# A change to a kernel

A Trainium2 kernel in raw Bass for eight cores. Each change is traced through the code before it is run; then its result is given, and at the end why.

## The inputs

From the reference program:

~~~python
D_MODEL = 2048
BATCH = 1
SEQ = 512
DEPTH = 1
CHUNK = 64
MIX_WIDTH = D_MODEL
HG_HEADS = 8
HG_HEAD_DIM = 128
HG_WIDTH = HG_HEADS * HG_HEAD_DIM
ATT_HEADS = 8
ATT_HEAD_DIM = 128
ATT_WIDTH = ATT_HEADS * ATT_HEAD_DIM
LEFT_CHUNKS = 8
BAND = (LEFT_CHUNKS + 1) * CHUNK
REL_CLIP = 128
D_FF = 5632
CONV_WIDTH = 3
PLE_DIM = 256
EPS = 1e-6
IN_SPLITS = (HG_WIDTH, HG_WIDTH, HG_WIDTH, HG_WIDTH, ATT_WIDTH, ATT_WIDTH, ATT_WIDTH)
IN_COLS = sum(IN_SPLITS)
kernel_name = "hybrid_hgrn2_chunkattn_convffn_ple"
_drawn_inputs = setup_inputs
def setup_inputs(seed: int = 0) -> dict:
    key = jax.random.key(seed)
    ks = jax.random.split(key, 20)
    f32 = jnp.float32
    nrm = lambda k, shape, s: jax.random.normal(k, shape, f32) * s
    return {
        "x": nrm(ks[0], (BATCH, SEQ, D_MODEL), 1.0),
        "p": nrm(ks[1], (DEPTH, BATCH, SEQ, PLE_DIM), 1.0),
        "norm_mix": 1.0 + nrm(ks[2], (DEPTH, D_MODEL), 0.02),
        "w_in": nrm(ks[3], (DEPTH, D_MODEL, IN_COLS), D_MODEL ** -0.5),
        "lb_logits": nrm(ks[4], (DEPTH + 1, HG_WIDTH), 0.5),
        "hg_norm": 1.0 + nrm(ks[5], (DEPTH, HG_HEAD_DIM), 0.02),
        "rel_bias": nrm(ks[6], (DEPTH, ATT_HEADS, 2 * REL_CLIP + 1), 0.5),
        "w_out": nrm(ks[7], (DEPTH, MIX_WIDTH, D_MODEL), MIX_WIDTH ** -0.5),
        "norm_ffn": 1.0 + nrm(ks[8], (DEPTH, D_MODEL), 0.02),
        "w_up": nrm(ks[9], (DEPTH, D_MODEL, 2 * D_FF), D_MODEL ** -0.5),
        "conv_w": nrm(ks[10], (DEPTH, CONV_WIDTH, 2 * D_FF), CONV_WIDTH ** -0.5),
        "conv_b": nrm(ks[11], (DEPTH, 2 * D_FF), 0.02),
        "w_down": nrm(ks[12], (DEPTH, D_FF, D_MODEL), D_FF ** -0.5),
        "norm_ple": 1.0 + nrm(ks[13], (DEPTH, D_MODEL), 0.02),
        "w_ple_gate": nrm(ks[14], (DEPTH, D_MODEL, D_MODEL), D_MODEL ** -0.5),
        "w_ple_proj": nrm(ks[15], (DEPTH, PLE_DIM, D_MODEL), PLE_DIM ** -0.5),
        "final_norm": 1.0 + nrm(ks[16], (D_MODEL,), 0.02),
    }
def setup_inputs(seed=0):
    import zlib
    import numpy as np
    out = dict(_drawn_inputs(seed))
    spreads = {}
    factors = {'norm_mix': 4.549,
     'hg_norm': 5.919,
     'norm_ffn': 12.469,
     'conv_b': 12.382,
     'norm_ple': 200.0,
     'final_norm': 24.528,
     'p': 8.0,
     'w_ple_gate': 8.0,
     'w_ple_proj': 8.0}
    for name, (base, spread) in spreads.items():
        noise = np.random.default_rng([zlib.crc32(name.encode()), seed]).standard_normal(out[name].shape)
        drawn = base * np.exp(spread * noise) if base else spread * noise
        out[name] = __import__('jax').numpy.asarray(drawn.astype(out[name].dtype))
    for name, factor in factors.items():
        out[name] = (out[name] * factor).astype(out[name].dtype)
    return out
~~~

## The kernel

This version passes the check below. Parts that the changes do not touch are left out, as marked.

~~~python
from contextlib import ExitStack
import concourse.bass as bass
from concourse import mybir
F32 = mybir.dt.float32
F32R = mybir.dt.float32r
U32 = mybir.dt.uint32
ALU = mybir.AluOpType
ACT = mybir.ActivationFunctionType
AX = mybir.AxisListType
CORES = 8
P = 128
S = 512
D = 2048
KT = D // P
HEADS = 8
# ... lines 16 to 18 left out
ST = S // P
HIST = S - P
Q0 = P - T
FFT = 5632 // P
PK = 2
EPS = 1e-6
# ... lines 25 to 33 stand in the diff
NEXT = [12, 0, 1, 4, 5, 2, 6, 7, 3, 8, 9, 10, 11]
EARLY = 3
UW = 2048
HW = UW // 2
NSPLIT = 4
AHEAD = NSPLIT - 1
DC = D // S
UC = FFT // 4
# ... lines 42 to 49 stand in the diff
assert not _own
for _kind, _count, _halves in [
        ("V", 4, 8),
        ("O", DC, KT // 2),
        ("U", 2 * UC, KT // 2),
        ("D", DC, FFT // 2),
        ("G", DC, KT // 2)]:
    for _c in range(_count):
        OF += [(_kind, _c, _k) for _k in range(_halves)]
        if (_kind, _c) == ("D", 0):
            OF += [("E", _e, _k) for _e in range(DC) for _k in range(PK // 2)]
FIRST, LAST = {}, {}
for _n, (_kind, _c, _) in enumerate(OF):
    FIRST.setdefault((_kind, _c), _n)
    LAST[_kind, _c] = _n
HALVES = len(OF)
SHARED = FIRST["E", 0]
MIXER = FIRST["O", 0]
def step_after(n, us):
    left = us
    while left > 0:
        n += 1
        left -= 5.2 if OF[n][0] in "KFV" else 1.4
    return n
OWN_TURNS = [(kind, step_after(LAST[kind, c], 1.0), c) for kind, c in OWN_PARTS]
RQ_AT = OWN_PARTS.index(("RQ", 0))
AQ_T = [at for kind, at, _ in OWN_TURNS if kind == "AQ"]
SC_AT, PT_AT = [], []
for _h in range(HEADS):
    SC_AT.append(max([LAST["K", _h] + 2, AQ_T[_h // GH] + 1] + [x + 2 for x in SC_AT[-1:]]))
    PT_AT.append(max([step_after(SC_AT[-1], 3.5)] + [x + 1 for x in PT_AT[-1:]]))
LEVEL_AT = [LAST["F", 3] + 2, LAST["F", 7] + 2]
HIST_AT = [LEVEL_AT[0] + LEVELS + 1, LEVEL_AT[1] + LEVELS]
LB_AT = LAST["K", 0] + 10
REC_AT = [LAST["V", 0] + 2, LAST["V", 1] + 2]
ATT_AT = [LAST["V", 2] + 2, LAST["V", 3] + 2]
H_SQUARED = [LAST["O", DC - 1] + 4, LAST["D", DC - 1] + 1]
H_TURN = {}
for _r, _kind in enumerate("OD"):
    for _c in range(DC):
        H_TURN[LAST[_kind, _c] + (3 if _c < DC - 1 else 2)] = (_r, _c)
assert LEVEL_AT[0] + LEVELS <= LEVEL_AT[1] and LEVEL_AT[1] + LEVELS <= REC_AT[0]
LOW_DVE = 3 * HW // 4
def level_offset(m):
    return 1024 - 1024 // m
def odd_blocks(ap, m):
    return ap.rearrange("p (b two m) -> p b two m", two=2, m=m)[:, :, 1, :]
def build(nc, xT, x_own, gains, w_all, lb_logits, hg_gain, bias_rows, halo_flag, conv, pT, masks, eye,
          gain_rows, outT):
    with ExitStack() as ctx:
        def sem(name):
            return ctx.enter_context(nc.semaphore(name))
        cursor = [(nc.sbuf_base + 63) // 64 * 64]
        def put(name, shape, dt=F32):
            size = 4
            for d in shape[1:]:
                size *= d
            off = cursor[0]
            cursor[0] += (size + 31) // 32 * 32
            return nc.alloc_sbuf_tensor_at(name, shape, dt, offset=off)
        ring = [put(f"ring{i}", [P, UW]) for i in range(RING)]
        w_hi = [put(f"w_hi{i}", [P, HW], F32R) for i in range(NSPLIT)]
        w_lo = [put(f"w_lo{i}", [P, HW], F32R) for i in range(NSPLIT)]
# ... lines 113 to 116 left out
        ones = put("ones", [P, P])
# ... lines 118 to 132 left out
        rstd = put("rstd", [P, S])
# ... lines 134 to 136 left out
        assert cursor[0] <= window_end
        cursor[0] = window_end
        p_own = put("p_own", [P, PK, OWN])
        y = put("y", [P, KT, T])
# ... lines 141 to 148 stand in the diff
        inter = put("inter", [P, HEADS, ST - 1, T])
        intra = [put(f"intra{g}", [P, GH, P]) for g in range(2)]
        head_at = cursor[0]
# ... lines 152 to 195 left out
        xs = put("xs", [P, KT, S])
# ... lines 197 to 215 left out
        assert cursor[0] <= xs_end
# ... lines 217 to 219 left out
        assert cursor[0] <= xs_end
        cursor[0] = xs_end
        a_at = cursor[0]
        a_hi = put("a_hi", [P, KT, S], F32R)
        a_lo = put("a_lo", [P, KT, S], F32R)
        a_end = cursor[0]
        for i in range(QUARTERS):
            cursor[0] = a_at + i % 2 * (a_end - a_at) // 2 + i // 2 * 4 * UW
            ring.append(put(f"ring{RING + i}", [P, UW]))
        ring += [middle] + early
        cursor[0] = a_end
# ... lines 231 to 237 stand in the diff
        const_in = sem("const_in")
        h_in = sem("h_in")
        row_in = sem("row_in")
# ... lines 241 to 248 stand in the diff
        hi_ready = sem("hi_ready")
        lo_ready = sem("lo_ready")
        lo_pool = sem("lo_pool")
        half_done = sem("half_done")
        tile_read = sem("tile_read")
# ... lines 254 to 265 left out
        pt_copied = sem("pt_copied")
# ... lines 267 to 315 left out
        slot_of, load_of, before = [], [], []
        last_in = {}
        for u in range(HALVES // 2):
# ... lines 319 to 325 left out
            before.append(last_in.get(i))
            load_of.append(1 if i not in last_in else load_of[last_in[i]] + 1)
# ... lines 328 to 341 stand in the diff
        @block.sync
        def _(sp):
            def load_x(i):
# ... lines 345 to 359 stand in the diff
                    if 2 * before[u] >= SHARED:
                        sp.wait_ge(lo_pool, 2 * before[u] + 2 - SHARED)
                elif slot_of[u] >= RING + QUARTERS:
                    sp.wait_ge(y_ready, 2)
                elif u >= RING:
                    sp.wait_ge(half_done, FIRST["V", 3] + 2 * ((slot_of[u] - RING) // 2) + 2)
                if u == HALVES // 2 - 1:
                    load_half(2 * u)
                    load_half(2 * u + 1)
                else:
                    sp.dma_start(ring[slot_of[u]][:], w_all[u]).then_inc(unit_in[slot_of[u]], 16)
            for i in range(DC):
                cols = slice(S * i, S * i + S)
                sp.wait_ge(*((res_act, i + 1) if i < 2 else (res_dve, i - 1)))
                sp.dma_start(outT[:, cols], h[0:OWN, cols]).then_inc(stored, 16)
            sp.wait_ge(stored, 16 * DC)
        @block.gpsimd
# ... lines 377 to 389 stand in the diff
                at = 4 * j
                pool.wait_ge(taps_ready, j + 1)
                nc.gpsimd.tensor_tensor(t1, t1, t0, ALU.add)
                nc.gpsimd.tensor_tensor(t2, t2, conv_c[:, at:at + 4, 3:4].to_broadcast([P, 4, OWN]),
                                        ALU.add).then_inc(pool_steps, 1)
                pool.wait_ge(pool_steps, j + 1)
                nc.gpsimd.tensor_tensor(t2, t2, t1, ALU.add).then_inc(conv_ready, 1)
                if half:
# ... lines 398 to 401 left out
                    nc.gpsimd.tensor_tensor(f_tmp[:], silu[:], t2, ALU.mult).then_inc(f_ready, 1)
                    pool.wait_ge(fh_ready, c + 1)
                    nc.gpsimd.tensor_tensor(f_both[:, 4 * c:4 * c + 4, OWN:], f_tmp[:],
                                            f_both[:, 4 * c:4 * c + 4, 0:OWN].bitcast(F32), ALU.subtract).then_inc(fl_ready, 1)
            for n in range(SHARED, HALVES + 4):
                if n == FIRST["G", 1]:
                    pool.wait_ge(row_in, 16)
                    pool.wait_ge(half_done, LAST["D", DC - 1] + 1)
# ... lines 410 to 412 left out
                for c in range(DC - 1):
                    if n == LAST["G", c] + 12:
                        cols = slice(S * c, S * c + S)
# ... lines 416 to 419 left out
                        nc.gpsimd.tensor_tensor(out_row[c][0:OWN, :], h[0:OWN, cols], row_gain(c),
                                                ALU.mult).then_inc(row_applied, 1)
                if n < HALVES:
                    pool.wait_ge(hi_ready, n + 1)
                    nc.gpsimd.tensor_tensor(w_lo[n % NSPLIT][:, LOW_DVE:], raw(n)[:, LOW_DVE:],
                                            w_hi[n % NSPLIT][:, LOW_DVE:].bitcast(F32), ALU.subtract).then_inc(lo_pool, 1)
        @block.scalar
        def _(act):
            def high(n):
                act.wait_ge(*landed(n))
# ... lines 430 to 440 stand in the diff
                    act.wait_ge(rstd_ready, 1)
                if i >= 2:
                    act.wait_ge(own_turned, i - 1)
                nc.scalar.activation(own_tok[i % 2][0:T, :], bank[2 + i % 2][0:T, :], ACT.Copy,
                                     scale=tok_rstd[0:T, ST:ST + 1]).then_inc(own_copied, 1)
            def take_own(i, kind, c):
                act.wait_ge(own_turned, i + 1)
                src = bank[6 + i % 2][:, 0:GH * T].rearrange("p (h t) -> p h t", t=T)
                if kind == "AQ":
                    inst = nc.scalar.activation(aq[:, GH * c:GH * c + GH, :], src, ACT.Copy)
# ... lines 451 to 461 left out
            def copy_prob(hd):
                act.wait_ge(pt_done, hd + 1)
                nc.scalar.activation(prob_t[:, hd, :, :].rearrange("p j t -> p (j t)"), bank[5][:, 0:ST * T],
                                     ACT.Copy).then_inc(pt_copied, 1)
            def sigmoids(hd):
                act.wait_ge(tile_read, HEADS + hd + 1)
# ... lines 468 to 478 left out
            def copy_hist(g):
                act.wait_ge(hist_done, g + 1)
                for i in range(2):
                    nc.scalar.activation(
                        inter[:, GH * g + 2 * i:GH * g + 2 * i + 2, :, :].rearrange("p h j t -> p (h j t)"),
                        bank[4 + i][:, 0:2 * (ST - 1) * T], ACT.Copy).then_inc(hist_copied, 1)
# ... lines 485 to 491 left out
            def copy_att(c):
                act.wait_ge(mix_done, 2 + c + 1)
                src = bank[4 + c][:, 0:GH * T].rearrange("p (h t) -> p h t", t=T)
                dst = y[:, HEADS + GH * c:HEADS + GH * c + GH, :]
# ... lines 496 to 509 left out
            def stream_high(r, c):
                act.wait_ge(nf_ready, DC * r + c + 1)
                tiles = slice(4 * c, 4 * c + 4)
                dst = n_both[:, tiles, 0:OWN] if r else n_hi[:, tiles, :]
                nc.scalar.activation(dst, n_f[:, tiles, 0:OWN if r else T], ACT.Copy).then_inc(n_high, 1)
            def copy_u(j):
                act.wait_ge(half_done, LAST["U", j] + 1)
# ... lines 517 to 527 left out
            def f_high(c):
                act.wait_ge(f_ready, c + 1)
                nc.scalar.activation(f_both[:, 4 * c:4 * c + 4, 0:OWN], f_tmp[:], ACT.Copy).then_inc(fh_ready, 1)
            def upper_gate(c):
                act.wait_ge(half_done, LAST["G", c] + 1)
                if c >= 2:
                    act.wait_ge(h_ready, 2 * DC + c - 1)
                nc.scalar.activation(g_sig[c % 2][0:OWN, :], bank[4 + c][OWN:2 * OWN, :], ACT.Copy).then_inc(gu_ready, 1)
            def sigmoid_gate(c):
# ... lines 537 to 542 left out
                else:
                    act.wait_ge(half_done, HALVES)
# ... lines 545 to 548 left out
            act.wait_ge(consts, 1)
            nc.scalar.activation(tok_root[:, 0:1], eps[:], ACT.Copy)
            act.wait_ge(gain_in, 16)
            for m in range(KT):
                if m % 2 == 0:
# ... lines 554 to 569 stand in the diff
            act.dma_start(flag[:], halo_flag).then_inc(const_in, 16)
            act.dma_start(mask[:], masks).then_inc(const_in, 16)
# ... lines 572 to 579 stand in the diff
            nc.scalar.activation(tok_root[:, 0:ST], bank[6][:, 0:2 * ST].rearrange("p (j two) -> p j two", two=2)[:, :, 0],
                                 ACT.Sqrt, bias=eps[:], scale=1.0 / D)
            nc.scalar.activation(tok_root[0:T, ST:ST + 1], bank[6][0:T, 2 * ST:2 * ST + 1],
                                 ACT.Sqrt, bias=eps[0:T, :], scale=1.0 / D).then_inc(root_ready, 1)
            for n in range(1, HALVES + 5):
# ... lines 585 to 587 left out
                for i, (kind, _, c) in enumerate(OWN_TURNS):
# ... lines 589 to 595 left out
                if 3 < n < HALVES - AHEAD:
# ... lines 597 to 644 left out
                if n == LAST["O", 1]:
                    nc.scalar.activation(p_hi[:], p_own[:], ACT.Copy).then_inc(ph_ready, 1)
# ... lines 647 to 654 left out
            for c in range(2):
                cols = slice(S * c, S * c + S)
                act.wait_ge(h_factored, 3)
                act.wait_ge(row_applied, c + 1)
                nc.scalar.activation(h[0:OWN, cols], out_row[c][0:OWN, :], ACT.Copy,
                                     scale=h_rstd[0:OWN, 2:3]).then_inc(res_act, 1)
        @block.vector
        def _(dve):
# ... lines 663 to 668 left out
            def low(n):
                dve.wait_ge(hi_ready, n + 1)
# ... lines 671 to 676 stand in the diff
                                               a_hi[:, m, :].bitcast(F32), ALU.mult, ALU.subtract).then_inc(nl_ready, 1)
            def lower_bounds():
# ... lines 679 to 683 left out
                nc.vector.tensor_tensor(lb[:, 1, :], lbl[:, 0, :], lb[:, 0, :], ALU.subtract)
                nc.vector.tensor_tensor(lb[:, 2, :], lbl[:, 1, :], lb[:, 0, :], ALU.subtract).then_inc(lb_step, 1)
                dve.wait_ge(lb_exp, 1)
                step(nc.vector.tensor_tensor(lb[:, 3, :], lb[:, 1, :], lb[:, 2, :], ALU.add))
# ... lines 688 to 690 left out
                step(nc.vector.tensor_tensor(lb[:, 4, :], lb[:, 1, :], lb[:, 3, :], ALU.mult))
                settle()
                step(nc.vector.tensor_scalar(lb[:, 5, :], lb[:, 4, :], -1.0, 1.0, ALU.mult, ALU.add))
                settle()
            def evac_tile(t, dst):
# ... lines 696 to 702 stand in the diff
                evac_tile(hd, k_sb[hd % 2])
            def softmax(hd):
# ... lines 705 to 708 left out
                nc.vector.scalar_tensor_tensor(prob[b][0:T, :], bank[4][0:T, :], float(P) ** -0.5, bias[0:T, hd, :],
                                               ALU.mult, ALU.add).then_inc(sc_read, 1)
# ... lines 711 to 716 left out
                nc.vector.tensor_scalar(prob[b][0:T, :], prob[b][0:T, :], row_inv[0:T, b:b + 1], None,
                                        ALU.mult).then_inc(sc_prob, 1)
# ... lines 719 to 723 left out
            def decays(hd):
# ... lines 725 to 735 left out
                nc.vector.scalar_tensor_tensor(k_hist[g][:, hd % GH, 1:HIST], k_sig[:, 1:HIST], rest,
                                               f_pre[:, 0:HIST - 1], ALU.mult, ALU.mult).then_inc(f_prep, 1)
# ... lines 738 to 780 left out
            def norm_o(g):
# ... lines 782 to 786 left out
                dst = y[:, GH * g:GH * g + GH, :]
                nc.vector.tensor_tensor(dst[:, :, 0:OWN], src[:, :, HALO:T], rs[:, :, HALO:T], ALU.mult)
                nc.vector.tensor_tensor(dst[:, :, OWN:T], src[:, :, 0:HALO], rs[:, :, 0:HALO], ALU.mult).then_inc(y_ready, 1)
            def y_low(i):
                dve.wait_ge(yh_ready, i + 1)
                cols = slice(GH * i, GH * i + GH)
                nc.vector.tensor_tensor(y_lo[:, cols, :], y[:, cols, :], y_hi[:, cols, :].bitcast(F32),
                                        ALU.subtract).then_inc(yl_ready, 1)
            def add_out(c):
# ... lines 796 to 798 left out
                cols = h[0:T, S * c:S * c + S]
                nc.vector.tensor_tensor(cols, cols, bank[c][0:T, :], ALU.add).then_inc(h_ready, 1)
            def add_down(c):
                dve.wait_ge(half_done, LAST["D", c] + 1)
                cols = h[0:OWN, S * c:S * c + S]
# ... lines 804 to 823 left out
            def stream_gain(r, c):
# ... lines 825 to 827 left out
                dst = n_f[:, 4 * c:4 * c + 4, :]
                g = gain[:, r + 1, 4 * c:4 * c + 4].unsqueeze(2)
                if r == 0:
                    nc.vector.tensor_tensor(dst[:, :, 0:HALO], src[:, :, OWN:T], g.to_broadcast([P, 4, HALO]), ALU.mult)
                    nc.vector.tensor_tensor(dst[:, :, HALO:T], src[:, :, 0:OWN], g.to_broadcast([P, 4, OWN]),
                                            ALU.mult).then_inc(nf_ready, 1)
                else:
                    nc.vector.tensor_tensor(dst[:, :, 0:OWN], src, g.to_broadcast([P, 4, OWN]), ALU.mult).then_inc(nf_ready, 1)
            def stream_low(r, c):
                dve.wait_ge(n_high, DC * r + c + 1)
                tiles = slice(4 * c, 4 * c + 4)
                hi, lo = (n_both[:, tiles, 0:OWN], n_both[:, tiles, OWN:]) if r else (n_hi[:, tiles, :], n_lo[:, tiles, :])
                nc.vector.tensor_tensor(lo, n_f[:, tiles, 0:OWN if r else T], hi.bitcast(F32), ALU.subtract).then_inc(n_ready, 1)
            def taps(j):
# ... lines 842 to 846 left out
                for i in range(3):
                    inst = nc.vector.tensor_tensor(tap[half][i][:], u[:, :, i:i + OWN],
                                                   conv_c[:, 4 * j:4 * j + 4, i:i + 1].to_broadcast([P, 4, OWN]), ALU.mult)
                inst.then_inc(taps_ready, 1)
            def sum_gate(c):
                dve.wait_ge(gu_ready, c + 1)
                sig = g_sig[c % 2][0:OWN, :]
                nc.vector.tensor_tensor(sig, sig, bank[4 + c][0:OWN, :], ALU.add).then_inc(gate_summed, 1)
            def apply_gate(c):
                dve.wait_ge(gs_ready, c + 1)
                dve.wait_ge(half_done, LAST["E", c] + 1)
                sig = g_sig[c % 2][0:OWN, :]
                step(nc.vector.tensor_tensor(sig, sig, bank[c][0:OWN, :], ALU.mult))
# ... lines 860 to 887 stand in the diff
            nc.vector.reciprocal(tok_rstd[0:T, ST:ST + 1], tok_root[0:T, ST:ST + 1])
            nc.vector.reciprocal(rstd[:], root[:]).then_inc(rstd_ready, 1)
            dve.wait_ge(rstd_ready, 1)
            for n in range(1, HALVES + 5):
# ... lines 892 to 894 left out
                for c in range(DC):
                    if n == LAST["O", c] + 1:
                        add_out(c)
                    if n == LAST["D", c] + 1:
                        add_down(c)
                for hd in range(HEADS):
                    if n == LAST["K", hd] + 1:
                        keys(hd)
                    if n == LAST["F", hd] + 1:
                        evac_tile(HEADS + hd, f_pre)
                if n - 1 in H_TURN:
                    stream_gain(*H_TURN[n - 1])
                if n - 3 in H_TURN:
                    stream_low(*H_TURN[n - 3])
                if n == LAST["D", DC - 1] + 1:
                    low(n + AHEAD - 1)
                if 3 < n < HALVES - AHEAD and n != LAST["D", DC - 1]:
                    low(n + AHEAD)
# ... lines 913 to 917 left out
                for hd in range(HEADS):
                    if n == SC_AT[hd] + 1:
# ... lines 920 to 941 left out
                if n == LAST["O", 1]:
                    dve.wait_ge(ph_ready, 1)
                    nc.vector.tensor_tensor(p_lo[:], p_own[:], p_hi[:].bitcast(F32), ALU.subtract).then_inc(pl_ready, 1)
# ... lines 945 to 952 left out
            cols = slice(2 * S, 3 * S)
            dve.wait_ge(row_moved, 1)
            dve.wait_ge(row_applied, 3)
            nc.vector.tensor_scalar(h[0:OWN, cols], out_row[2][0:OWN, :], h_rstd[0:OWN, 2:3], None,
                                    ALU.mult).then_inc(res_dve, 1)
            cols = slice(3 * S, 4 * S)
            nc.vector.scalar_tensor_tensor(h[0:OWN, cols], h[0:OWN, cols], h_rstd[0:OWN, 2:3], row_gain(DC - 1),
                                           ALU.mult, ALU.mult).then_inc(res_dve, 1)
        @block.tensor
        def _(pe):
            def parts(n, kk, width):
                cols = slice(kk * width, (kk + 1) * width)
# ... lines 965 to 982 stand in the diff
                    hi, lo = parts(n, kk, S)
                    for j in range(ST):
                        if kt == 0 and c == 0:
                            if j < 2:
                                pe.wait_ge(tile_read, 2 * HEADS - 1 + j)
                            else:
                                pe.wait_ge(own_copied, len(OWN_PARTS) - 3 + j)
                        if kt == 0 and c:
                            pe.wait_ge(iv_act if j % 2 == 0 else iv_dve, 2 * (c - 1) + j // 2 + 1)
                        x_hi, x_lo = a_hi[:, kt, j * P:(j + 1) * P], a_lo[:, kt, j * P:(j + 1) * P]
                        nc.tensor.matmul(bank[j][:], x_hi, hi, start=kt == 0, stop=False)
                        nc.tensor.matmul(bank[j][:], x_lo, hi, start=False, stop=False)
                        mm = nc.tensor.matmul(bank[j][:], x_hi, lo, start=False, stop=kt == KT - 1)
                        if kt == KT - 1 and j < ST - 1:
                            mm.then_inc(iv_done, 1)
                return mm
            def own_columns(n, k, out, x_hi, x_lo, t0, t1, tiles, ready=None):
                for kk in range(2):
                    kt = 2 * k + kk
                    if ready is not None:
                        pe.wait_ge(ready[0], ready[1] + kt // 4 + 1)
                    hi, lo = parts(n, kk, S)
                    nc.tensor.matmul(out, x_hi[:, kt, t0:t1], hi, start=kt == 0, stop=False)
                    nc.tensor.matmul(out, x_lo[:, kt, t0:t1], hi, start=False, stop=False)
                    mm = nc.tensor.matmul(out, x_hi[:, kt, t0:t1], lo, start=False, stop=kt == tiles - 1)
                return mm
            def paired_columns(n, k, out, both, tiles, ready):
                for kk in range(2):
                    kt = 2 * k + kk
                    if ready is not None:
                        pe.wait_ge(ready[0], ready[1] + kt // 4 + 1)
                    hi, lo = parts(n, kk, S)
                    if kt < tiles - 1:
                        nc.tensor.matmul(out[:], both[:, kt, :], hi, start=kt == 0, stop=False)
                    mm = nc.tensor.matmul(out[0:OWN, :], both[:, kt, 0:OWN], lo, start=False, stop=False)
                    if kt == tiles - 1:
                        mm = nc.tensor.matmul(out[:], both[:, kt, :], hi, start=False, stop=True)
                return mm
            def half_unit(n):
                kind, i, k = OF[n]
                pe.wait_ge(lo_ready, n + 1)
                if n >= SHARED:
                    pe.wait_ge(lo_pool, n - SHARED + 1)
                if kind in "KF":
                    mm = window_tile(n, kind, i, k)
                elif kind == "V":
                    mm = window_values(n, i, k)
                elif kind in ("AQ", "RQ", "OG"):
# ... lines 1031 to 1033 left out
                    mm = own_columns(n, k, bank[2 + s % 2][0:T, :], a_hi, a_lo, S - T, S, KT)
                elif kind == "O":
                    if k == 0:
                        pe.wait_ge(iv_dve if i % 2 else iv_act, 6 + i // 2 + 1)
                    mm = own_columns(n, k, bank[i][0:T, :], y_hi, y_lo, 0, T, KT, (yl_ready, 0) if i == 0 else None)
                elif kind == "U":
                    if k == 0:
                        pe.wait_ge(*((u_copied, i - 1) if i >= 2 else (h_ready, i + 1)))
                    mm = own_columns(n, k, bank[i % 2][0:T, :], n_hi, n_lo, 0, T, KT, (n_ready, 0) if i == 0 else None)
                elif kind == "D":
                    mm = paired_columns(n, k, bank[4 + i], f_both, FFT, (fl_ready, 0) if i == 0 else None)
                elif kind == "E":
# ... lines 1046 to 1048 left out
                    mm = own_columns(n, k, bank[i][0:OWN, :], p_hi, p_lo, 0, OWN, PK)
                else:
                    if i < DC - 1:
                        mm = paired_columns(n, k, bank[4 + i], n_both, KT, (n_ready, DC) if i == 0 else None)
                    else:
# ... lines 1054 to 1064 stand in the diff
                pe.wait_ge(own_copied, i + 1)
                if i >= 2:
                    pe.wait_ge(own_ready, i - 1)
                for c in range(GH):
                    mm = nc.tensor.transpose(bank[6 + i % 2][:, c * T:(c + 1) * T], own_tok[i % 2][0:T, c * P:(c + 1) * P],
                                             ident[0:T, 0:T])
                mm.then_inc(own_turned, 1)
            def scores(hd):
                pe.wait_ge(tile_read, hd + 1)
                pe.wait_ge(own_ready, hd // GH + 1)
                if hd:
                    pe.wait_ge(sc_read, hd)
# ... lines 1077 to 1084 stand in the diff
                mm.then_inc(pt_done, 1)
            def level(g, lvl):
                if lvl == 0:
# ... lines 1088 to 1095 left out
                dst = bank[6 + lvl % 2]
                for c in range(GH):
                    cols = slice(c * P, (c + 1) * P)
                    if lvl == 0:
                        mm = nc.tensor.matmul(dst[:, cols], kg[g][:, cols], qg[g][:, cols], start=True, stop=True)
                    else:
                        m = 2 ** (lvl - 1)
                        out = dst[:, c * P // 2:(c + 1) * P // 2].rearrange("p (b m) -> p b m", m=m)
                        mm = nc.tensor.matmul(out, kg[g][:, cols], odd_blocks(qg[g][:, cols], m), start=True, stop=True)
                mm.then_inc(lvl_done, 1)
            def history(g):
                pe.wait_ge(lvl_ready, LEVELS * g + LEVELS)
                if g == 0:
                    pe.wait_ge(sc_read, HEADS)
                    pe.wait_ge(pt_copied, HEADS)
                else:
                    pe.wait_ge(hist_copied, 2)
                for i in range(GH):
                    for j in range(ST - 1):
                        at = (i % 2 * (ST - 1) + j) * T
                        mm = nc.tensor.matmul(bank[4 + i // 2][:, at:at + T], k_hist[g][:, i, j * P:(j + 1) * P],
                                              qg[g][:, i * P + Q0:(i + 1) * P], start=True, stop=True)
                mm.then_inc(hist_done, 1)
# ... lines 1119 to 1121 left out
            def mix_recurrence(g):
# ... lines 1123 to 1127 left out
                for i in range(GH):
# ... lines 1129 to 1131 left out
                    mm = nc.tensor.matmul(out, iv[:, ST - 1, i * P:(i + 1) * P], intra[g][:, i, Q0:P], start=False, stop=True)
                mm.then_inc(mix_done, 1)
            def sum_o(g):
# ... lines 1135 to 1137 left out
                nc.tensor.matmul(bank[7][:, 0:GH * T], ones[:], o_sq[:, 0:GH * T], start=True, stop=True).then_inc(hg_ms, 1)
            def mix_attention(c):
# ... lines 1140 to 1142 left out
                for i in range(GH):
                    for j in range(ST):
                        mm = nc.tensor.matmul(bank[4 + c][:, i * T:(i + 1) * T], iv[:, j, i * P:(i + 1) * P],
                                              prob_t[:, GH * c + i, j, :], start=j == 0, stop=j == ST - 1)
                mm.then_inc(mix_done, 1)
            def turn_h(r, c):
# ... lines 1149 to 1152 left out
                for k in range(4):
                    kt = 4 * c + k
                    mm = nc.tensor.transpose(bank[4 + c][:, k * tokens:(k + 1) * tokens],
                                             h[0:tokens, kt * P:(kt + 1) * P], ident[0:tokens, 0:tokens])
                mm.then_inc(h_turned, 1)
# ... lines 1158 to 1162 left out
            def turn_u(j):
                pe.wait_ge(u_copied, j + 1)
                pe.wait_ge(*((taps_ready, j - 1) if j >= 2 else (h_ready, 2 + j + 1)))
                for k in range(4):
# ... lines 1167 to 1179 stand in the diff
                        turn_own(i)
                for hd in range(HEADS):
                    if n == SC_AT[hd]:
# ... lines 1183 to 1278 left out
~~~

## The check

Each version is built for the chip and then run in the instruction-level simulator with its race detector on. The run must end, and the outputs must be finite and agree with the reference within bounds. A version can fail by a data race, a semaphore race, a deadlock, NaN or inf, wrong values, a read of memory that it has not written, or a refusal by the build. The simulator fills memory that was never written with NaN and refuses most reads of bytes that still belong to an earlier tile.

## Change 1, to the kernel above

~~~diff
--- before.py
+++ after.py
@@ -25,9 +25,8 @@
 LOWEST = -3.3895314e38
 LEVELS = 8
 GH = 4
-POOL_SQ = list(range(0, KT, 2))
-ACT_SQ = list(range(1, KT, 2))
-SQ_AFTER = [5, 12]
+SQUARES = 6
+EARLY_SQ = {4: 0, 6: 1, 8: 2, 10: 3, 12: 4}
 RING = 4
 QUARTERS = 8
 MORE = QUARTERS + 1
@@ -42,8 +41,9 @@
 OWN_PARTS = [("AQ", 0), ("AQ", 1), ("OG", 0), ("OG", 1), ("RQ", 0), ("RQ", 1)]
 OF = []
 _own = [(_kind, _c, _k) for _kind, _c in OWN_PARTS for _k in range(8)]
-for (_kind, _h), _follow in zip([(_kind, _h) for _kind in "KF" for _h in range(HEADS)],
-                                [(0, 0), (0, 4), (4, 0)] + [(2, 2), (3, 2), (2, 3)] * 2 + [(2, 2), (3, 2), (3, 0)] + [(0, 0)] * 4):
+OF += [("K", _h, _k) for _k in range(2) for _h in range(2)]
+for (_kind, _h), _follow in zip([(_kind, _h) for _kind in "KF" for _h in range(HEADS)][2:],
+                                [(0, 4)] + [(3, 3)] * 2 + [(2, 3), (2, 2), (3, 2), (2, 3), (2, 2), (3, 2), (4, 0)] + [(0, 0)] * 4):
     for _k in range(2):
         OF.append((_kind, _h, _k))
         OF += [_own.pop(0) for _ in range(_follow[_k])]
@@ -141,8 +141,8 @@
         cursor[0] -= 4 * KT * T
         n_hi = put("n_hi", [P, KT, T], F32R)
         score_at = cursor[0]
-        sq = [put(f"sq{i}", [P, S]) for i in range(3)]
-        sq_sum = [put(f"sq_sum{i}", [P, S]) for i in range(2)]
+        sq = [put(f"sq{i}", [P, S]) for i in range(SQUARES)]
+        sq_sum = put("sq_sum", [P, S])
         cursor[0] = score_at
         own_tok = [put(f"own_tok{i}", [P, S]) for i in range(2)]
         cursor[0] = score_at
@@ -231,7 +231,10 @@
         assert cursor[0] <= nc.sbuf_usable_end, (cursor[0], nc.sbuf_usable_end)
         bank = [ctx.enter_context(nc.psum_tensor(f"bank{i}", [P, S], F32)) for i in range(8)]
         unit_in = [sem(f"unit_in{i}") for i in range(RING + MORE + EARLY)]
-        first_in = [sem(f"first_in{i}") for i in range(4)]
+        piece_in = [sem(f"piece_in{i}") for i in range(4)]
+        first_in = [sem(f"first_in{i}") for i in range(2)]
+        piece_hi = sem("piece_hi")
+        piece_lo = sem("piece_lo")
         last_in_half = [sem(f"last_in_half{i}") for i in range(2)]
         x_in = [sem(f"x_in{i}") for i in range(8)]
         gain_in = sem("gain_in")
@@ -241,8 +244,8 @@
         consts = sem("consts")
         nh_ready = sem("nh_ready")
         nl_ready = sem("nl_ready")
-        sq_ready = [sem("sq_ready_pool"), sem("sq_ready_act")]
-        sq_added = [sem("sq_added_pool"), sem("sq_added_dve")]
+        sq_ready = sem("sq_ready")
+        sq_added = sem("sq_added")
         ms_done = sem("ms_done")
         root_ready = sem("root_ready")
         rstd_ready = sem("rstd_ready")
@@ -328,14 +331,16 @@
             slot_of.append(i)
             last_in[i] = u
         def landed(n):
-            if n < 4:
-                return first_in[n], 16
+            if 2 <= n < 4:
+                return first_in[n - 2], 16
             if n >= HALVES - 2:
                 return last_in_half[n - HALVES + 2], 16
             return unit_in[slot_of[n // 2]], 16 * (load_of[n // 2] - (slot_of[n // 2] < 2))
         def raw(n):
             at = n % 2 * HW
             return ring[slot_of[n // 2]][:, at:at + HW]
+        def tile_bank(t):
+            return bank[4 + t if t < 2 else t % 2]
         def row_gain(c):
             return (gain_row, late_row)[c // 2][0:OWN, c % 2 * S:c % 2 * S + S]
         block = ctx.enter_context(nc.Block())
@@ -345,15 +350,19 @@
                 sp.dma_start(xs[:, 2 * i:2 * i + 2, :], xT[:, 2 * i:2 * i + 2, :]).then_inc(x_in[i], 16)
             def load_half(n):
                 sp.dma_start(raw(n), w_all[n // 2][:, n % 2 * HW:n % 2 * HW + HW]).then_inc(landed(n)[0], 16)
-            load_x(0)
-            load_half(0)
-            for i in range(1, 4):
-                load_x(i)
-            load_half(1)
+            def load_piece(i, part):
+                cols = slice(i * HW + part * HW // 2, i * HW + (part + 1) * HW // 2)
+                sp.dma_start(ring[0][:, cols], w_all[0][:, cols]).then_inc(piece_in[2 * part + i], 16)
+            for part in range(2):
+                load_x(part)
+                load_piece(0, part)
+                load_piece(1, part)
+            load_x(2)
+            load_x(3)
+            load_half(2)
+            load_half(3)
             for i in range(4, 8):
                 load_x(i)
-            load_half(2)
-            load_half(3)
             for u in range(2, HALVES // 2):
                 if before[u] is not None:
                     sp.wait_ge(lo_ready, 2 * before[u] + 2)
@@ -377,13 +386,6 @@
         def _(pool):
             nc.gpsimd.memset(ones[:], 1.0)
             nc.gpsimd.memset(eps[:], EPS).then_inc(consts, 1)
-            nc.gpsimd.memset(sq_sum[0][:], 0.0).then_inc(sq_added[0], 1)
-            for i, m in enumerate(POOL_SQ):
-                pool.wait_ge(x_in[m // 2], 16)
-                pool.wait_ge(sq_added[0], i + 1)
-                nc.gpsimd.tensor_tensor(sq[0][:], xs[:, m, :], xs[:, m, :], ALU.mult).then_inc(sq_ready[0], 1)
-                pool.wait_ge(sq_ready[0], i + 1)
-                nc.gpsimd.tensor_tensor(sq_sum[0][:], sq_sum[0][:], sq[0][:], ALU.add).then_inc(sq_added[0], 1)
             for j in range(2 * UC):
                 c, half = divmod(j, 2)
                 t0, t1, t2 = (tap[half][i][:] for i in range(3))
@@ -430,11 +432,14 @@
                 if n >= NSPLIT:
                     act.wait_ge(half_done, n - NSPLIT + 1)
                 nc.scalar.activation(w_hi[n % NSPLIT][:], raw(n), ACT.Copy).then_inc(hi_ready, 1)
+            def high_piece(i, part):
+                cols = slice(part * HW // 2, (part + 1) * HW // 2)
+                act.wait_ge(piece_in[2 * part + i], 16)
+                nc.scalar.activation(w_hi[i][:, cols], raw(i)[:, cols], ACT.Copy).then_inc((piece_hi, hi_ready)[part], 1)
             def square(m):
-                i = ACT_SQ.index(m)
-                if i >= 2:
-                    act.wait_ge(sq_added[1], i)
-                nc.scalar.activation(sq[1 + i % 2][:], xs[:, m, :], ACT.Square).then_inc(sq_ready[1], 1)
+                if m >= SQUARES:
+                    act.wait_ge(sq_added, max(1, m - SQUARES))
+                nc.scalar.activation(sq[m % SQUARES][:], xs[:, m, :], ACT.Square).then_inc(sq_ready, 1)
             def copy_own(i, kind, c):
                 act.wait_ge(half_done, LAST[kind, c] + 1)
                 if i == 0:
@@ -554,16 +559,25 @@
                     act.wait_ge(x_in[m // 2], 16)
                 nc.scalar.activation(a_hi[:, m, :], xs[:, m, :], ACT.Copy,
                                      scale=gain[:, 0, m:m + 1]).then_inc(nh_ready, 1)
-                if m == 1:
-                    high(0)
-                if m == 9:
-                    high(1)
-                if m in SQ_AFTER:
-                    square(ACT_SQ[SQ_AFTER.index(m)])
-            high(2)
-            for m in ACT_SQ[len(SQ_AFTER):]:
+                if m == 0:
+                    high_piece(0, 0)
+                    high_piece(1, 0)
+                if m == 3:
+                    high_piece(0, 1)
+                    high_piece(1, 1)
+                if m == 7:
+                    high(2)
+                    high(3)
+                if m in EARLY_SQ:
+                    square(EARLY_SQ[m])
+            for m in range(len(EARLY_SQ), 8):
                 square(m)
-            high(3)
+            high(4)
+            for m in range(8, 12):
+                square(m)
+            high(5)
+            for m in range(12, KT):
+                square(m)
             act.dma_start(ident[:], eye).then_inc(const_in, 16)
             act.dma_start(lbl[:], lb_logits).then_inc(const_in, 16)
             act.dma_start(hgn[:], hg_gain).then_inc(const_in, 16)
@@ -572,8 +586,6 @@
             act.dma_start(p_own[:], pT).then_inc(const_in, 16)
             act.dma_start(bias[0:T], bias_rows).then_inc(const_in, 16)
             act.dma_start(conv_c[:], conv).then_inc(const_in, 16)
-            high(4)
-            high(5)
             high(6)
             act.wait_ge(ms_done, 1)
             nc.scalar.activation(root[:], bank[7][:], ACT.Sqrt, bias=eps[:], scale=1.0 / D)
@@ -671,6 +683,11 @@
                 cols = slice(0, LOW_DVE if n >= SHARED else HW)
                 nc.vector.tensor_tensor(w_lo[n % NSPLIT][:, cols], raw(n)[:, cols], w_hi[n % NSPLIT][:, cols].bitcast(F32),
                                         ALU.subtract).then_inc(lo_ready, 1)
+            def low_piece(i, part):
+                cols = slice(part * HW // 2, (part + 1) * HW // 2)
+                dve.wait_ge(*((piece_hi, i + 1) if part == 0 else (hi_ready, i + 1)))
+                nc.vector.tensor_tensor(w_lo[i][:, cols], raw(i)[:, cols], w_hi[i][:, cols].bitcast(F32),
+                                        ALU.subtract).then_inc((piece_lo, lo_ready)[part], 1)
             def window_low(m):
                 dve.wait_ge(nh_ready, m + 1)
                 nc.vector.scalar_tensor_tensor(a_lo[:, m, :], xs[:, m, :], gain[:, 0, m:m + 1],
@@ -696,7 +713,7 @@
                 dve.wait_ge(half_done, (LAST["K", t] if t < HEADS else LAST["F", t - HEADS]) + 1)
                 if t > HEADS:
                     dve.wait_ge(f_prep, t - HEADS)
-                nc.vector.tensor_tensor(dst[:], bank[t % 2][:], rstd[:], ALU.mult).then_inc(tile_read, 1)
+                nc.vector.tensor_tensor(dst[:], tile_bank(t)[:], rstd[:], ALU.mult).then_inc(tile_read, 1)
             def keys(hd):
                 if hd >= 2:
                     dve.wait_ge(sc_done, hd - 1)
@@ -860,28 +877,31 @@
                 settle()
                 cols = h[0:OWN, S * c:S * c + S]
                 nc.vector.tensor_tensor(cols, cols, sig, ALU.add).then_inc(h_ready, 1)
-            nc.vector.memset(sq_sum[1][:], 0.0).then_inc(sq_added[1], 1)
-            def add_square(i):
-                dve.wait_ge(sq_ready[1], i + 1)
-                dve.wait_ge(sq_added[1], i + 1)
-                nc.vector.tensor_tensor(sq_sum[1][:], sq_sum[1][:], sq[1 + i % 2][:], ALU.add).then_inc(sq_added[1], 1)
+            def add_square(m):
+                dve.wait_ge(sq_ready, m + 1)
+                if m > 1:
+                    dve.wait_ge(sq_added, m - 1)
+                nc.vector.tensor_tensor(sq_sum[:], sq[0][:] if m == 1 else sq_sum[:], sq[m % SQUARES][:],
+                                        ALU.add).then_inc(sq_added, 1)
             for m in range(KT):
                 window_low(m)
-                if m == 1:
-                    low(0)
-                if m == 9:
-                    low(1)
-                if m in SQ_AFTER:
-                    add_square(SQ_AFTER.index(m))
-            low(2)
-            for i in range(len(SQ_AFTER), len(ACT_SQ)):
-                add_square(i)
-            dve.wait_ge(sq_added[0], len(POOL_SQ) + 1)
-            dve.wait_ge(sq_added[1], len(ACT_SQ) + 1)
-            nc.vector.tensor_tensor(sq_sum[1][:], sq_sum[1][:], sq_sum[0][:], ALU.add).then_inc(sq_added[1], 1)
-            low(3)
+                if m == 0:
+                    low_piece(0, 0)
+                    low_piece(1, 0)
+                if m == 3:
+                    low_piece(0, 1)
+                    low_piece(1, 1)
+                if m == 7:
+                    low(2)
+                    low(3)
+            for m in range(1, 8):
+                add_square(m)
             low(4)
+            for m in range(8, 12):
+                add_square(m)
             low(5)
+            for m in range(12, KT):
+                add_square(m)
             low(6)
             dve.wait_ge(root_ready, 1)
             nc.vector.reciprocal(tok_rstd[:, 0:ST], tok_root[:, 0:ST])
@@ -965,18 +985,30 @@
                 return w_hi[n % NSPLIT][:, cols], w_lo[n % NSPLIT][:, cols]
             def window_tile(n, kind, i, k):
                 t = i + (HEADS if kind == "F" else 0)
-                out = bank[t % 2][:]
-                if k == 0 and t >= 2:
+                out = tile_bank(t)[:]
+                if k == 0 and t >= 4:
                     pe.wait_ge(tile_read, t - 1)
                 for kk in range(8):
                     kt = 8 * k + kk
-                    if n < 2:
-                        pe.wait_ge(nl_ready, kt + 1)
                     hi, lo = parts(n, kk, P)
                     nc.tensor.matmul(out, hi, a_hi[:, kt, :], start=kt == 0, stop=False)
                     nc.tensor.matmul(out, hi, a_lo[:, kt, :], start=False, stop=False)
                     mm = nc.tensor.matmul(out, lo, a_hi[:, kt, :], start=False, stop=kt == KT - 1)
                 return mm
+            def first_tiles(k):
+                for kk in range(8):
+                    kt = 8 * k + kk
+                    pe.wait_ge(nl_ready, kt + 1)
+                    for i in range(2):
+                        n = 2 * k + i
+                        pe.wait_ge(*((piece_lo, i + 1) if kt < 4 else (lo_ready, n + 1)))
+                        out = tile_bank(i)[:]
+                        hi, lo = parts(n, kk, P)
+                        nc.tensor.matmul(out, hi, a_hi[:, kt, :], start=kt == 0, stop=False)
+                        nc.tensor.matmul(out, hi, a_lo[:, kt, :], start=False, stop=False)
+                        mm = nc.tensor.matmul(out, lo, a_hi[:, kt, :], start=False, stop=kt == KT - 1)
+                        if kk == 7:
+                            mm.then_inc(half_done, 1)
             def window_values(n, c, k):
                 for kk in range(2):
                     kt = 2 * k + kk
@@ -1054,11 +1086,12 @@
                         mm = own_columns(n, k, bank[4 + i][0:OWN, :], n_both[:, :, 0:OWN], n_both[:, :, OWN:], 0, OWN, KT)
                 mm.then_inc(half_done, 1)
             def window_norm():
-                pe.wait_ge(sq_added[1], len(ACT_SQ) + 2)
-                nc.tensor.matmul(bank[7][:], ones[:], sq_sum[1][:], start=True, stop=True)
+                pe.wait_ge(sq_added, KT - 1)
+                pe.wait_ge(consts, 1)
+                nc.tensor.matmul(bank[7][:], ones[:], sq_sum[:], start=True, stop=True)
                 for j in range(ST + 1):
                     cols = slice(j * P, (j + 1) * P) if j < ST else slice(S - T, S)
-                    mm = nc.tensor.matmul(bank[6][0:cols.stop - cols.start, 2 * j:2 * j + 2], sq_sum[1][:, cols],
+                    mm = nc.tensor.matmul(bank[6][0:cols.stop - cols.start, 2 * j:2 * j + 2], sq_sum[:, cols],
                                           ones[:, 0:2], start=True, stop=True)
                 mm.then_inc(ms_done, 1)
             def turn_own(i):
@@ -1077,8 +1110,7 @@
                 nc.tensor.matmul(bank[4][0:T, :], aq[:, hd, :], k_sb[hd % 2][:], start=True, stop=True).then_inc(sc_done, 1)
             def transpose_prob(hd):
                 pe.wait_ge(sc_prob, hd + 1)
-                if hd:
-                    pe.wait_ge(pt_copied, hd)
+                pe.wait_ge(*((pt_copied, hd) if hd else (tile_read, 2)))
                 for j in range(ST):
                     mm = nc.tensor.transpose(bank[5][:, j * T:(j + 1) * T], prob[hd % 2][0:T, j * P:(j + 1) * P],
                                              ident[0:T, 0:T])
@@ -1167,13 +1199,15 @@
                     mm = nc.tensor.transpose(bank[2 + j % 2][:, k * T:(k + 1) * T], u_tok[j % 2][0:T, k * P:(k + 1) * P],
                                              ident[0:T, 0:T])
                 mm.then_inc(u_turned, 1)
-            for n in range(HALVES):
+            first_tiles(0)
+            first_tiles(1)
+            for n in range(4, HALVES):
                 half_unit(n)
                 if n in H_TURN:
                     turn_h(*H_TURN[n])
                 if n == H_SQUARED[0]:
                     sort_tokens()
-                if n == 2:
+                if n == 4:
                     window_norm()
                 for i, (_, at, _) in enumerate(OWN_TURNS):
                     if n == at:
~~~

### Trace

1. The diff, hunk by hunk.
- Constants: `SQUARES = 6` and `EARLY_SQ` replace the Pool/ACT square lists.
- `OF`: K0 and K1 halves are interleaved first; a new follow list spreads the 48 own-column halves.
- SBUF: six `sq` tiles and one `sq_sum` at `score_at`.
- Semaphores: `piece_in`, `piece_hi`, `piece_lo` are new; `first_in`, `sq_ready` and `sq_added` are reshaped.
- `landed`, `tile_bank`: tiles 0 and 1 move to banks 4 and 5.
- SP: unit 0 is loaded in four pieces.
- Pool: its squares are removed.
- ACT: `high_piece`, and a new order of squares and `high`.
- DVE: `low_piece`, a new `add_square`, and `evac_tile` reads `tile_bank(t)`.
- PE: `first_tiles`, `window_norm` at n == 4, `transpose_prob(0)` waits on `tile_read`, and the loop starts at 4.

2. Does the new follow list consume all own halves? It has 1 + 2 + 7 + 4 = 14 entries against 14 remaining tiles (K2 to K7, F0 to F7). Sums: 4 + 12 + (5+4+5+5+4+5+4 = 32) = 48 = 6 × 8. `assert not _own` holds.

3. Pieces. `load_piece(i, part)` fills columns `i*1024 + part*512` of `ring[0]`. `raw(i)` for i = 0, 1 is that same ring slot, and part 0 covers kk 0 to 3. ACT waits `piece_in[2*part+i]` at 16. `low_piece` waits `piece_hi` i+1 or `hi_ready` i+1. In `first_tiles(0)`, kt 0 to 3 waits `piece_lo` i+1, and kt 4 to 7 waits `lo_ready` 1 or 2; `first_tiles(1)` waits 3 and 4. Halves n = 2k+i match `OF[0..3]` = K0k0, K1k0, K0k1, K1k1. `half_done` rises once per half in that order. Halves 2 and 3 use `first_in[0]` and `first_in[1]`. Each reader has its writer.

4. Squares. `square(6)` overwrites `sq[0]` after `sq_added` 1, which means squares 0 and 1 were added. `square(8)` overwrites `sq[2]` after 2; `square(15)` overwrites `sq[3]` after 9, later than needed for square 9. `add_square(1)` takes `sq[0]` and `sq[1]` and so writes `sq_sum` before anything reads it. The final value is 15 = KT - 1, as `window_norm` waits, and `ones` is covered by `consts`. Does this stretch block? `high(4)` needs `half_done` 1, which `first_tiles(0)` gives from `nl_ready` 8 and `lo_ready` 2, both independent of the squares. `window_norm` after half 4 needs `lo_ready` 5, and `low(4)` follows adds 1 to 7. The prologue completes.

5. Banks. Tiles 0 and 1 sit in banks 4 and 5; tiles 2 and 3 are the first use of banks 0 and 1, so no wait is needed, and tile 4 waits `tile_read` 3. `scores(0)` writes bank 4 after `tile_read` 1, and `transpose_prob(0)` writes bank 5 after `tile_read` 2. The two interleaved groups in `first_tiles` use different banks; the Trainium skill's page on PSUM makes the `first_mm` clear local to one 2 KiB bank, so they do not disturb each other.

6. SBUF. `sq` plus `sq_sum` now takes 7 × 2 KiB = 14 KiB where 10 KiB stood. What lies past `head_at` is in left-out lines, so whether an early DMA overlaps cannot be formed from the print.

7. Schedule of `OF`. Indices: 0 to 3 are K0/K1; K2 is at 4 and 5, with four AQ0 halves at 6 to 9. K3k0 is at 10, AQ0 halves 4 to 6 at 11 to 13, K3k1 at 14, and the last AQ0 half at 15. So `LAST["K",2] = 5` and `LAST["AQ",0] = 15`. `step_after(15, 1.0)`: n = 16 is an AQ half, 1.0 - 1.4 < 0, giving 16. So `AQ_T[0] = 16` and `SC_AT[0] = max(2 + 2, 16 + 1) = 17`.

8. Can `keys(2)` proceed? It is called on DVE when `n == LAST["K", hd] + 1`, so n = 6. Its first line is `if hd >= 2: dve.wait_ge(sc_done, hd - 1)`, thus `sc_done` 1. The printed increment of `sc_done` is in `scores(hd)`, the first at PE n == `SC_AT[0]` = 17, after `half_unit(17)`. That half unit waits `lo_ready` 18.

9. How far has DVE got at n = 6? The prologue issued lows 0 to 6. The loop issues `low(n + AHEAD)` for n > 3 with AHEAD = 3: n = 4 gives `low(7)`, n = 5 gives `low(8)`. At n = 6 the `keys` call stands before `low(9)` in the loop body, so `lo_ready` is 9. PE runs halves up to 8, then `half_unit(9)` waits `lo_ready` 10. DVE waits for a score after half 17; PE waits for `low(9)` behind that wait. The Trainium skill's page on TensorE describes the VectorE queue as strict FIFO, so `low(9)` cannot overtake it.

10. Does the same arithmetic clear the earlier order? There K1 was followed by four own halves and K2k0 by four more: K2k1 at 13, last AQ0 half at 12, `AQ_T[0]` = 13, `SC_AT[0]` = 14. `keys(2)` at n = 14 comes after `low(16)`, so PE reaches half 14 and its score. The earlier order is live; the new list moves K2k1 ahead of all of AQ0 and inverts the order.

11. Could another path release it? `scores(0)` also waits `own_ready` 1, which needs AQ0's eighth half at n = 15, itself beyond the PE stop at 9. `k_sb` still has two buffers (`k_sb[hd % 2]`), so nothing lifts the wait.

12. Forecast: DVE is expected to stand at `keys(2)` and PE at half 9 on every schedule. The possible overlap of step 6 is unseen. A hang is the likely first failure.

Verdict before the run: it deadlocks (chance of passing: 3 in 100).

### Result

The version deadlocked.

~~~text
DeadlockException: Deadlock detected!
simulate(): machine quiescent with 47 timeline(s) still parked — deadlock:
  core 0 I-1168: parked on SemWait { wait: SyncWait { sync_type: semaphore, id: 149, ant_name: Some("half_done"), wait_mode: sem_ge_imm, wait_value: Some(10), wait_reg: None }, receive_overhead_ns: 8 }
  core 0 I-186: parked on SemWait { wait: SyncWait { sync_type: semaphore, id: 147, ant_name: Some("lo_ready"), wait_mode: sem_ge_imm, wait_value: Some(10), wait_reg: None }, receive_overhead_ns: 0 }
  core 0 I-2907: parked on SemWait { wait: SyncWait { sync_type: semaphore, id: 157, ant_name: Some("sc_done"), wait_mode: sem_ge_imm, wait_value: Some(1), wait_reg: None }, receive_overhead_ns: 11 }
  core 0 I-4572: parked on SemWait { wait: SyncWait { sync_type: semaphore, id: 147, ant_name: Some("lo_ready"), wait_mode: sem_ge_imm, wait_value: Some(10), wait_reg: None }, receive_overhead_ns: 29 }
[cut]
~~~

## Trying a fix

Steps 7 to 10 found it. `sc_done` 1 is the wait of `keys(2)`; `lo_ready` 10 fits `half_unit(9)` and SP's reload, `half_done` 10 fits `high(13)`; the rest is cut. `keys(3)` at n = 15 would stick too. A repair must put `K2k1` after AQ0; the fault is the follow list.

~~~diff
--- before.py
+++ after.py
@@ -44,5 +44,5 @@
 OF += [("K", _h, _k) for _k in range(2) for _h in range(2)]
 for (_kind, _h), _follow in zip([(_kind, _h) for _kind in "KF" for _h in range(HEADS)][2:],
-                                [(0, 4)] + [(3, 3)] * 2 + [(2, 3), (2, 2), (3, 2), (2, 3), (2, 2), (3, 2), (4, 0)] + [(0, 0)] * 4):
+                                [(8, 0), (2, 2), (3, 2)] + [(2, 3), (2, 2), (3, 2), (2, 3), (2, 2), (3, 2), (3, 0)] + [(0, 0)] * 4):
     for _k in range(2):
         OF.append((_kind, _h, _k))
~~~

The list has 14 entries and sums to 8 + 9 + 31 = 48. AQ0 ends at 12 and K2 at 13, so `SC_AT[0]` is 14, while `low(16)` precedes `keys(2)`. `SC_AT[1]` is 16 and `keys(3)` comes at 18. From index 13 on the order equals the passing kernel's. `LB_AT` becomes 12 instead of 11. The main risk is the larger square area, whose neighbours past `head_at` are unseen, or a race that the hang hid. Chance of passing: 77 in 100.

The patched version passed the check.

The run confirms that the new order ends the wait cycle and that the larger square area passes as it stands; the patched version was not run on a chip. The patch cures the fault. It gives up K2's adjacent halves and the new spread of own halves. "A repair must put `K2k1` after AQ0" is false. With the last half of AQ0 right after `K2k1`, `SC_AT[0]` is `LAST["K", 2] + 3`, which still lets PE reach the score. Calling `keys(2)`, and likewise `keys(3)`, at a later n in the DVE loop would also break the cycle.

## Why change 1 failed

An in-order engine may wait only for a count whose producer can be reached with the work already issued ahead of that wait. So `SC_AT[hd - 2]` may be at most `LAST["K", hd] + 3`, since `low(n + AHEAD)` stands behind `keys` in the loop. The old order of `OF` kept that bound; no printed assert does.

The rule comes from the code's own waits and issue order, with VectorE strict FIFO by the Trainium skill's page on TensorE, so a chip would likely hang too (not run).

The trace in hindsight. Steps 7 to 9 decided it, and the turns they count hold on recounting. So does step 10's account of the older order.

One remark in step 4 is false: `sq_added` 9 is not "later than needed for square 9". `add_square(m)` brings the count to m, so 9 is exactly the count at which square 9 has been added. The wait is still sufficient and the verdict does not turn on it.

Step 6 rested on left-out lines. The patched version keeps the same `SQUARES` tiles and passes, so whatever lies past `head_at` did no harm in that run. Step 11 takes the `own_ready` source from partly left-out lines; the cycle does not need it.

To carry over. When a change reorders a shared work list, recompute each derived turn and check that no in-order engine meets a wait whose producer needs work queued behind that wait, here `keys` against `scores` and `low`.
